# A change to a kernel

A Trainium2 kernel in Tile. Each change is traced through the code before it is run; then its result is given, and at the end why.

## The inputs

From the reference program:

~~~python
D_MODEL = 1024
BATCH = 1
SEQ = 4096
DEPTH = 1
N_MIXERS = 4
EPS = 1e-6
NEG = -1e30
BIG = 1e30
T5_BUCKETS = 32
T5_MAX_DIST = 128
ATTN_HEADS = 16
HEAD_DIM = D_MODEL // ATTN_HEADS
KV_HEADS = 4
GQA = ATTN_HEADS // KV_HEADS
Q_BLOCK = 128
SWA_WINDOW = 128
RWKV_HEAD = 64
RWKV_HEADS = D_MODEL // RWKV_HEAD
RWKV_LORA_W = 64
RWKV_LORA_A = 64
RWKV_GN_EPS = 64e-5
NSA_CMP_LEN = 32
NSA_CMP_STRIDE = 16
NSA_CMP_HIDDEN = 128
NSA_SEL_LEN = 64
NSA_TOPK = 16
NSA_WINDOW = 512
NSA_SEL_QCHUNK = 64
LRU_WIDTH = 1280
LRU_BLOCKS = 16
LRU_BLOCK = LRU_WIDTH // LRU_BLOCKS
LRU_C = 8.0
CONV_WIDTH = 4
kernel_name = "hybrid_swa_rwkv7_nsa_rglru_trunk"
~~~

The reference program's inputs, by name, type and shape:

~~~text
x: float32 [1, 4096, 1024]
t5_table: float32 [32, 16]
norm_g: float32 [1, 1024]
final_g: float32 [1024]
a_w_in: float32 [1, 1024, 2560]
a_sinks: float32 [1, 16]
a_w_out: float32 [1, 1024, 1024]
b_mu: float32 [0, 6, 1024]
b_w_in: float32 [0, 1024, 4096]
b_w0: float32 [0, 1024]
b_w1: float32 [0, 1024, 64]
b_w2: float32 [0, 64, 1024]
b_a0: float32 [0, 1024]
b_a1: float32 [0, 1024, 64]
b_a2: float32 [0, 64, 1024]
b_k_k: float32 [0, 1024]
b_k_a: float32 [0, 1024]
b_r_k: float32 [0, 16, 64]
b_lnx_w: float32 [0, 1024]
b_lnx_b: float32 [0, 1024]
b_w_out: float32 [0, 1024, 1024]
c_w_in: float32 [0, 1024, 3632]
c_cmp_pos_k: float32 [0, 32, 64]
c_cmp_k_w1: float32 [0, 2048, 128]
c_cmp_k_w2: float32 [0, 128, 64]
c_cmp_pos_v: float32 [0, 32, 64]
c_cmp_v_w1: float32 [0, 2048, 128]
c_cmp_v_w2: float32 [0, 128, 64]
c_w_out: float32 [0, 1024, 1024]
d_w_in: float32 [0, 1024, 2560]
d_conv_w: float32 [0, 4, 1280]
d_conv_b: float32 [0, 1280]
d_gate_a_w: float32 [0, 16, 80, 80]
d_gate_a_b: float32 [0, 1280]
d_gate_x_w: float32 [0, 16, 80, 80]
d_gate_x_b: float32 [0, 1280]
d_lambda: float32 [0, 1280]
d_w_out: float32 [0, 1280, 1024]
~~~

## The kernel

This version passes the check below.

~~~python
import math
from contextlib import ExitStack
import numpy as np
import concourse.bass as bass
import concourse.tile as tile
from concourse import mybir
from concourse._compat import with_exitstack
F32 = mybir.dt.float32
F16 = mybir.dt.float16
I32 = mybir.dt.int32
AF = mybir.ActivationFunctionType
OP = mybir.AluOpType
AX = mybir.AxisListType
T = 4096
D = 1024
H = 16
G = 4
HD = 64
P = 128
KC = D // P
TB = 256
NTB = T // TB
WIN = 128
BUCKETS = 32
MAX_DIST = 128
EPS = 1e-6
BIG = 1e34
SX = 2.0 ** 6
SW = 2.0 ** 6
SQ = 2.0 ** 4
SP = 2.0 ** 10
SY = 2.0 ** 2
SO = 2.0 ** 8
PROJ = SX * SW
SCORE = SQ * SQ * math.sqrt(HD)
YS = SY / (SQ * SP * 2.0 * PROJ)
def one_hot_buckets():
    exact = BUCKETS // 2
    hot = np.zeros((BUCKETS, 2 * WIN), np.float32)
    for y in range(2 * WIN):
        d = (WIN - 1 - y) % WIN
        b = d
        if d >= exact:
            b = exact + int(math.log(d / exact) / math.log(MAX_DIST / exact) * (BUCKETS - exact))
            b = min(b, BUCKETS - 1)
        hot[b, y] = 1.0
    return hot
@with_exitstack
def tile_swa_block(ctx, tc, x, xt, t5, norm_g, final_g, w_q, w_kv, w_z, sinks, w_out, hot, out):
    nc = tc.nc
    NQ, NKV = H * HD, G * HD
    const = ctx.enter_context(tc.tile_pool(name="const", bufs=1))
    work = ctx.enter_context(tc.tile_pool(name="work", bufs=1))
    start = ExitStack()
    ramp = start.enter_context(tc.tile_pool(name="ramp", bufs=1))
    pools = {}
    def open_attn():
        start.close()
        pools["attn"] = ctx.enter_context(tc.tile_pool(name="attn", bufs=1, reuse_waits="tile"))
    def atile(shape, dt, tag, bufs):
        return pools["attn"].tile(shape, dt, tag=tag, name=tag, bufs=bufs)
    psum = ctx.enter_context(tc.tile_pool(name="psum", bufs=1, space=bass.MemoryType.PSUM))
    dram = ctx.enter_context(tc.tile_pool(name="dram", bufs=1, space=bass.MemoryType.DRAM))
    def ps(tag, bufs=1, shape=(P, 512), dt=F32):
        return psum.tile(list(shape), dt, tag=tag, name=tag, bufs=bufs)
    gs = const.tile([P, KC], F32, name="gs")
    mhalf = const.tile([P, 1], F32, name="mhalf")
    nc.vector.memset(mhalf, -0.5)
    warm = const.tile([P, 1], F32, name="warm")
    nc.scalar.activation(warm, mhalf, AF.Square)
    xin, xf = {}, {}
    def load_xin(tb):
        xi = work.tile([P, 2, D], F32, tag="xin", name="xin", bufs=1)
        for t in range(2):
            xin[tb, t] = xi[:, t, :]
            r0 = tb * TB + t * P
            nc.sync.dma_start(xin[tb, t], x[r0:r0 + P, :])
    def load_xf(tb):
        for i in range(2):
            xf[tb, i] = work.tile([P, 4, TB], F32, tag="xf", name="xf", bufs=2)
            nc.sync.dma_start(xf[tb, i], xt[tb, :, 4 * i:4 * i + 4, :])
    def load_kv(kc):
        st = work.tile([P, 512], F32, tag=("q00", "q01", "q10", "q11", "z00", "z01", "z10", "z11")[kc], name="wst",
                       bufs=1)
        nc.sync.dma_start(st, w_kv[kc * P:(kc + 1) * P, :])
        return st
    load_xin(0)
    load_xf(0)
    nc.scalar.dma_start(gs, norm_g.rearrange("(c p) -> p c", p=P))
    kv = [load_kv(kc) for kc in range(KC)]
    th = const.tile([BUCKETS, H], F32, name="th")
    nc.scalar.dma_start(th, t5)
    hb = work.tile([BUCKETS, 2 * WIN], F32, tag="mc", name="hb", bufs=4)
    nc.scalar.dma_start(hb, hot)
    s1 = const.tile([P, H], F32, name="s1")
    nc.scalar.dma_start(s1, bass.AP(tensor=sinks.tensor, offset=sinks.offset, ap=[[0, P], [1, H]]))
    ORDER = (("11", "X"), ("s1", "Z"), ("s2", "X"), ("12", "W"), ("s3", "X"), ("s4", "Z"), ("22", "X"))
    LEFT = ("11", "s1", "s2", "12", "s3", "s4", "22")
    RIGHT = ("11", "t1", "t2", "21", "t3", "22", "t4")
    PLAIN = {"q": 2, "z": 3, "o": 3}
    POOLED = ("22",)
    BLOCKS = ("11", "12", "21", "22")
    STATIC = 90
    ZBLOCKS = (7, 9, 2, 3)
    OBLOCKS = (16, 16, 24, 33)
    PAIRS_BY = {0: (1, 4, 2, 3), 1: (2, 2, 2, 1), 2: (3, 1, 0, 2)}
    QSUMS_IN, FIFTH_IN, SPREAD_IN, XLOAD = 5, 12, 8, 6
    SUMS = {"q": (14, 19, 25, 38), "z": (41, 52, 53, 55), "o": (60, 69, 73, 76)}
    FIFTH = 5
    HOME = {"11": 0, "21": 1, "22": 2, "12": 3}
    wq = [const.tile([P, 4, 2, 512], F16, name=f"wq{n}") for n in range(4)]
    wkv = const.tile([P, KC, 2, 512], F16, name="wkv")
    wqs = {n: dram.tile([P, 4, 2, 512], F16, name=f"wqs{n}") for n in (1, 2, 4, 5, 6)}
    wzs = {n: dram.tile([P, 4, 2, 512], F16, name=f"wzs{n}") for n in set(LEFT) | set(BLOCKS)}
    wos = {n: dram.tile([P, 4, 2, 512], F16, name=f"wos{n}") for n in set(RIGHT) | set(BLOCKS)}
    stored = {}
    def store(where, w, c=None):
        stored[id(where)] = stored.get(id(where), 0) + (4 if c is None else 1)
        nc.scalar.dma_start(where if c is None else where[:, c], w)
    def split(hi, lo, f, scale):
        nc.scalar.activation(hi, f, AF.Copy, scale=scale)
        nc.vector.scalar_tensor_tensor(lo, f, scale, hi, op0=OP.mult, op1=OP.subtract)
    def split_pool(hi, lo, f, scale):
        nc.gpsimd.tensor_tensor(f, f, scale.to_broadcast([P, 512]), op=OP.mult)
        nc.gpsimd.tensor_copy(hi, f)
        nc.gpsimd.tensor_tensor(lo, f, hi, op=OP.subtract)
    def load_pair(w, c, st):
        for j in range(2):
            nc.sync.dma_start(st[:, j, :], w[(4 * j + c) * P:(4 * j + c + 1) * P, :])
        return st
    def factor(name, left, st):
        def blk(i, j):
            return st[:, j - 1, (i - 1) * 512:i * 512] if left else st[:, i - 1, (j - 1) * 512:j * 512]
        if name[0] not in "st":
            return blk(int(name[0]), int(name[1]))
        dst, l, r, op = {"s1": ((2, 1), (2, 1), (2, 2), OP.add), "s2": ((1, 1), (2, 1), (1, 1), OP.subtract),
                         "s3": ((2, 2), (2, 2), (1, 1), OP.subtract), "s4": ((1, 2), (1, 2), (1, 1), OP.subtract),
                         "t1": ((1, 2), (1, 2), (1, 1), OP.subtract), "t2": ((2, 2), (2, 2), (1, 2), OP.subtract),
                         "t3": ((1, 1), (2, 2), (1, 1), OP.subtract), "t4": ((2, 1), (2, 1), (2, 2), OP.subtract)}[name]
        nc.gpsimd.tensor_tensor(blk(*dst), blk(*l), blk(*r), op=op)
        return blk(*dst)
    def g_of(name, left, c):
        return gs[:, 4 * int(name[1]) - 4 + c:4 * int(name[1]) - 3 + c] if left else SO
    def to_dram(where, c, f, scale):
        w = work.tile([P, 2, 512], F16, tag="op", name="wsp", bufs=4)
        split(w[:, 0], w[:, 1], f, scale)
        store(where, w, c)
    def plain_q(name, c, st):
        w = wq[HOME[name]]
        split(w[:, c, 0], w[:, c, 1], factor(name, True, st), g_of(name, True, c))
    def plain_z(name, raw):
        w = work.tile([P, 4, 2, 512], F16, tag="ws", name="ws", bufs=4)
        for c in range(4):
            (split_pool if name in POOLED else split)(w[:, c, 0], w[:, c, 1], factor(name, True, raw[c]),
                                                      g_of(name, True, c))
        WS["z", name] = w
        store(wzs[name], w)
    def plain_o(c):
        st = load_pair(w_out, c, atile([P, 2, D], F32, "r", 1))
        for name in BLOCKS:
            to_dram(wos[name], c, factor(name, False, st), SO)
    def sums(s, w, c, left, to):
        keep = []
        def load():
            keep.append(load_pair(w, c, work.tile([P, 2, D], F32, tag="stage", name="wst", bufs=1)))
        def scale(j):
            nc.scalar.activation(keep[0][:, j, :], keep[0][:, j, :], AF.Copy, scale=gs[:, 4 * j + c:4 * j + c + 1])
        at("load", s, load)
        if left:
            for j in range(2):
                at("high", s + 3, scale, j)
        for i, (n, name) in enumerate((n, name) for n, name in enumerate(LEFT if left else RIGHT) if name[0] in "st"):
            at("sum", s + 4 + i // 2, lambda name=name: keep.append(factor(name, left, keep[0])))
            at_split(s + 5 + i // 2, lambda n=n, name=name, i=i: to(s + 5 + i // 2, n, name, c, keep[1 + i]))
    def sum_to(s, where, c, f, scale):
        w = work.tile([P, 2, 512], F16, tag="wsp", name="wsp", bufs=3)
        nc.scalar.activation(w[:, 0], f, AF.Copy, scale=scale)
        at("turn", s + 1, lambda: store(where, w, c))
        return lambda: nc.vector.scalar_tensor_tensor(w[:, 1], f, scale, w[:, 0], op0=OP.mult, op1=OP.subtract)
    def sum_q(s, n, name, c, f):
        return sum_to(s, wqs[n], c, f, 1.0)
    def sum_z(s, n, name, c, f):
        return sum_to(s, wzs[name], c, f, 1.0)
    def sum_o(s, n, name, c, f):
        return sum_to(s, wos[name], c, f, SO)
    ji = work.tile([P, 512], I32, tag="mc", name="ji", bufs=4)[:, :P]
    nc.gpsimd.iota(ji, pattern=[[1, P]], base=0, channel_multiplier=-1)
    ident = const.tile([P, P], F32, name="ident")
    nc.vector.tensor_scalar(ident, ji, 0.0, None, op0=OP.is_equal)
    own_m = const.tile([P, P], F16, name="own_m")
    nc.vector.tensor_scalar(own_m, ji, 0.0, None, op0=OP.is_ge)
    ij = work.tile([P, 512], I32, tag="mc", name="ij", bufs=4)[:, :HD]
    for a in range(2):
        nc.gpsimd.iota(ij[a * HD:(a + 1) * HD], pattern=[[-1, HD]], base=0, channel_multiplier=1)
    sel = const.tile([P, HD], I32, name="sel")
    nc.vector.tensor_scalar(sel, ij, 0.0, None, op0=OP.is_ge)
    pre = work.tile([P, 4, P], F32, tag="xt4", name="pre", bufs=1)
    nc.vector.memset(pre[:, 0, HD:], -BIG)
    nc.vector.memset(pre[:, 1, :HD], 0.0)
    for r in range(2):
        nc.vector.tensor_scalar(pre[:, r, r * HD:(r + 1) * HD], ij, 0.0, -BIG, op0=OP.is_lt, op1=OP.mult)
    nc.vector.tensor_scalar(gs, gs, SW, None, op0=OP.mult)
    xs = {}
    sq = {}
    def x_square(tb, t):
        sq[tb, t] = work.tile([P, 1], F32, tag="rs", name="rs", bufs=2)
        nc.scalar.activation(xin[tb, t], xin[tb, t], AF.Square, accum_out=sq[tb, t])
    def power(s, scale, eps, tag):
        ms = work.tile([P, 1], F32, tag=tag + "ms", name="ms", bufs=2)
        nc.vector.tensor_scalar(ms, s, scale, eps, op0=OP.mult, op1=OP.add)
        rr = work.tile([P, 1], F32, tag=tag + "rr", name="rr", bufs=2)
        nc.gpsimd.tensor_tensor(rr, ms, mhalf, op=OP.pow)
        return rr
    def x_factor(tb):
        for t in range(2):
            xs[tb, t] = power(sq.pop((tb, t)), 1.0 / (D * SX * SX), EPS / (SX * SX), "x")
    rows = {}
    def x_row(tb):
        p = ps("tp", 2)[:, 0:TB]
        for t in range(2):
            nc.tensor.transpose(p[:, t * P:(t + 1) * P], xs[tb, t].to_broadcast([P, P]), ident)
        rows[tb] = p
    def x_scale(tb, i):
        f = xf[tb, i]
        nc.vector.tensor_tensor(f, f, rows[tb][:, None, :].to_broadcast([P, 4, TB]), op=OP.mult)
    XB, XS = {}, {}
    def x_split(tb, i):
        d = work.tile([P, 4, 2, TB], F16, tag=f"xb{i}", name="xb", bufs=1)
        nc.scalar.activation(d[:, :, 0, :], xf[tb, i], AF.Copy)
        XB[tb, i] = d
        return lambda: nc.vector.tensor_tensor(d[:, :, 1, :], xf[tb, i], d[:, :, 0, :], op=OP.subtract)
    def x_blk(tb, i, j):
        return xf[tb, i - 1][:, :, (j - 1) * P:j * P]
    SUM = {"t1": ((1, 2), (1, 2), (1, 1)), "t2": ((1, 2), (2, 2), (1, 2)),
           "t3": ((1, 1), (1, 2), (1, 1)), "t4": ((2, 1), (2, 1), (1, 2))}
    def x_sum(tb, n):
        dst, l, r = (x_blk(tb, *b) for b in SUM[n])
        nc.gpsimd.tensor_tensor(dst, l, r, op=OP.subtract)
    def x_sum_split(tb, n):
        s = x_blk(tb, *SUM[n][0])
        d = work.tile([P, 4, 2, P], F16, tag=f"x{n}", name="xs", bufs=1)
        nc.scalar.activation(d[:, :, 0, :], s, AF.Copy)
        XS[tb, n] = d
        return lambda: nc.vector.tensor_tensor(d[:, :, 1, :], s, d[:, :, 0, :], op=OP.subtract)
    PASSES = ((0, 0), (0, 1), (1, 0))
    def right_x(tb, name, kc, xi):
        if name[0] == "t":
            return XS[tb, name][:, kc, xi, :]
        i, t = int(name[0]) - 1, int(name[1]) - 1
        return XB[tb, i][:, kc, xi, t * P:(t + 1) * P]
    WS = {}
    def load_s(key, name, src):
        assert stored[id(src)] == 4, name
        WS[key, name] = work.tile([P, 4, 2, 512], F16, tag="ws", name="ws", bufs=4)
        nc.sync.dma_start(WS[key, name], src)
    def stream(key, name):
        return lambda kc, wi: WS[key, name][:, kc, wi, :]
    def left_q(name):
        n = LEFT.index(name)
        return (lambda kc, wi: wq[n][:, kc, wi, :]) if n < len(wq) else stream("q", name)
    def load_fifth():
        w = work.tile([P, 4, 2, 512], F16, tag="stage", name="wq4", bufs=1)
        assert stored[id(wqs[4])] == 4
        nc.sync.dma_start(w, wqs[4])
        wq.append(w)
    def load_q(n):
        assert stored[id(wqs[n])] == 4, n
        nc.sync.dma_start(wq[n], wqs[n])
    def left_q_plain(name):
        return lambda kc, wi: wq[HOME[name]][:, kc, wi, :]
    def left_z(name):
        return stream("z", name)
    def product_t(tb, left, right, p, place, fresh):
        for c in range(4):
            k = 0
            for kc in range(4):
                for wi, xi in PASSES:
                    nc.tensor.matmul(place(p, c), left(kc, wi)[:, c * P:(c + 1) * P], right_x(tb, right, kc, xi),
                                     start=fresh and c == 0 and k == 0, stop=c == 3 and k == 11,
                                     skip_group_check=not fresh)
                    k += 1
    def place_q(p, c):
        return p.rearrange("p (b s c i) -> p b c s i", b=2, s=2, c=2)[:, c // 2, c % 2]
    def place_z(p, c):
        return p[:, c * P:(c + 1) * P]
    def xx(tb, xi, kc):
        return XB[tb, kc // 4][:, kc % 4, xi, :]
    def proj_k(tb, gp, p):
        k = 0
        for kc in range(KC):
            for wi, xi in PASSES:
                nc.tensor.matmul(p[:, gp * TB:(gp + 1) * TB], wkv[:, kc, wi, gp * P:(gp + 1) * P], xx(tb, xi, kc),
                                 start=k == 0, stop=k == 23)
                k += 1
    Q, V, Z = {}, {}, {}
    K = const.tile([P, 2, 2, 2, P + TB], F16, name="K")
    nc.vector.memset(K[:, :, :, :, TB:], 0.0)
    def copy_m(p, scale):
        m = work.tile([P, 512], F32, tag="mc", name="mc", bufs=4)
        nc.scalar.activation(m, p, AF.Copy, scale=scale)
        return m
    def add_m(p, m):
        c = work.tile([P, 512], F32, tag="cc", name="cc", bufs=2)
        nc.vector.tensor_tensor(c, p, m, op=OP.add)
        return c
    def add_mm(a, b):
        c = work.tile([P, 512], F32, tag="cc", name="cc", bufs=2)
        nc.gpsimd.tensor_tensor(c, a, b, op=OP.add)
        return c
    def done_q(tb, gp, t, f):
        q = work.tile([P, 2, 512], F16, tag=f"q{gp}{t}", name="q", bufs=1)
        half = [slice(e * HD, (e + 1) * HD) for e in range(2)]
        for e in range(2):
            nc.scalar.activation(q[half[e], e], f[half[e]], AF.Copy, scale=SQ / PROJ)
        Q[tb, gp, t] = q
        def low():
            for e in range(2):
                nc.vector.scalar_tensor_tensor(q[half[1 - e], e], f[half[e]], SQ / PROJ, q[half[e], e], op0=OP.mult,
                                               op1=OP.subtract)
        return low
    keys_of = []
    def shift_k(tb):
        keys_of.clear()
        nc.vector.tensor_copy(K[:, :, :, :, 0:P], K[:, :, :, :, TB:])
    def evac_k(tb, p):
        keys_of.append(tb)
        pv = p.rearrange("p (g t) -> p g t", g=2)
        half = [slice(e * HD, (e + 1) * HD) for e in range(2)]
        for e in range(2):
            nc.scalar.activation(K[half[e], e, 0, :, P:], pv[half[e]], AF.Copy, scale=SQ / PROJ)
        for e in range(2):
            nc.vector.scalar_tensor_tensor(K[half[e], e, 1, :, P:], pv[half[e]], SQ / PROJ, K[half[e], e, 0, :, P:],
                                           op0=OP.mult, op1=OP.subtract)
        for e in range(2):
            nc.scalar.activation(K[half[1 - e], e, 0, :, P:], K[half[e], e, 0, :, P:], AF.Copy)
        def low():
            for e in range(2):
                nc.vector.tensor_copy(K[half[1 - e], e, 1, :, P:], K[half[e], e, 1, :, P:])
        return low
    def first_kv():
        pk, pv = bank(("k", 0), "a"), bank(("v", 0), "b")
        n = 0
        for kc in range(KC):
            for wi, xi in PASSES:
                for a in range(2):
                    nc.tensor.matmul(pk[:, a * TB:(a + 1) * TB], wkv[:, kc, wi, a * P:(a + 1) * P], xx(0, xi, kc),
                                     start=n == 0, stop=n == 47)
                    nc.tensor.matmul(pv[:, a * TB:(a + 1) * TB], xx(0, xi, kc)[:, a * P:(a + 1) * P],
                                     wkv[:, kc, wi, NKV:], start=n == 0, stop=n == 47)
                    n += 1
    def proj_v(tb, t, p):
        k = 0
        for kc in range(KC):
            for wi, xi in PASSES:
                nc.tensor.matmul(p[:, t * TB:(t + 1) * TB], xx(tb, xi, kc)[:, t * P:(t + 1) * P],
                                 wkv[:, kc, wi, NKV:], start=k == 0, stop=k == 23)
                k += 1
    VF, DV = {}, {}
    DF = {}
    def evac_v(tb, p):
        v = work.tile([P, 2, 2, NKV], F16, tag="v", name="v", bufs=2)
        V[tb] = v
        pv = p.rearrange("p (t f) -> p t f", t=2)
        f = work.tile([P, 2, NKV], F32, tag="vf", name="vf", bufs=2)
        VF[tb] = f
        nc.scalar.activation(f, pv, AF.Copy, scale=SQ / PROJ)
        nc.scalar.activation(v[:, :, 0, :], pv, AF.Copy, scale=SQ / PROJ)
        return lambda: nc.vector.tensor_tensor(v[:, :, 1, :], f, v[:, :, 0, :], op=OP.subtract)
    def diff_v(tb):
        f = VF[tb]
        d = work.tile([P, 2, NKV], F32, tag="mc", name="df", bufs=4)
        if tb:
            nc.gpsimd.tensor_tensor(d[:, 0], f[:, 0], VF[tb - 1][:, 1], op=OP.subtract)
        else:
            nc.gpsimd.tensor_copy(d[:, 0], f[:, 0])
        nc.gpsimd.tensor_tensor(d[:, 1], f[:, 1], f[:, 0], op=OP.subtract)
        DF[tb] = d
    def split_dv(tb):
        d = DF.pop(tb)
        dv = work.tile([P, 2, 2, NKV], F16, tag="dv", name="dv", bufs=1)
        DV[tb] = dv
        nc.scalar.activation(dv[:, :, 0, :], d, AF.Copy)
        return lambda: nc.vector.tensor_tensor(dv[:, :, 1, :], d, dv[:, :, 0, :], op=OP.subtract)
    def done_z(tb, gp, t, f):
        z = work.tile([P, 512], F32, tag=f"z{gp}{t}", name="z", bufs=1)
        nc.scalar.activation(z, f, AF.Tanh, scale=0.5 / PROJ)
        Z[tb, gp, t] = z
        return lambda: nc.vector.scalar_tensor_tensor(z, z, 1.0, f, op0=OP.add, op1=OP.mult)
    bias = const.tile([P, H // 2, HD + P], F32, name="bias")
    sink = const.tile([P, G, 2, 2], F32, name="sink")
    gf = const.tile([P, D], F32, name="gf")
    def bias_rows():
        pe = ps("tp", 2)
        nc.tensor.matmul(pe[:H, :2 * WIN], th, hb, start=True, stop=True)
        return pe
    def make_bias(pe):
        row = work.tile([H, 2 * WIN], F32, tag="cc", name="row", bufs=2)
        nc.vector.tensor_scalar(row, pe[:H, :2 * WIN], SCORE, None, op0=OP.mult)
        COPIES = 16
        scr = dram.tile([H, COPIES, 2 * WIN], F32, name="scr")
        nc.sync.dma_start(scr, row[:, None, :].to_broadcast([H, COPIES, 2 * WIN]))
        def spread():
            for e in range(2):
                for i in range(0, HD, COPIES):
                    src = bass.AP(tensor=scr.tensor, offset=scr.offset + e * COPIES * 2 * WIN + HD - 1 - i,
                                  ap=[[2 * WIN - 1, COPIES], [2 * COPIES * 2 * WIN, H // 2], [1, HD + P]])
                    nc.sync.dma_start(bias[e * HD + i:e * HD + i + COPIES], src)
        s4 = s1.rearrange("p (g c e) -> p g c e", g=G, c=2)
        for e in range(2):
            for r in range(2):
                nc.vector.tensor_scalar(sink[e * HD:(e + 1) * HD, :, r, :], s4[e * HD:(e + 1) * HD, :, :, e], -1.0,
                                        None, op0=OP.mult)
        return spread
    class Pair:
        def __init__(self, tb, gp, t):
            self.tb, self.gp, self.t = tb, gp, t
            self.first = tb == 0 and t == 0
            self.s, self.pt, self.pm, self.c = {}, {}, {}, None
            self.steps = [0, 0]
        def step(self, e, n):
            assert self.steps[e] == n, (self.tb, self.gp, self.t, e, n)
            self.steps[e] = n + 1
        def scores(self, e):
            for r in range(2):
                self.half(e, r)
        def half(self, e, r):
            assert keys_of == [self.tb]
            q = Q[self.tb, self.gp, self.t]
            s = ps("s", 2, (P, 2, 256))
            for hp in range(2):
                lhs = q[:, e, (2 * hp + r) * P:(2 * hp + r + 1) * P]
                for hl in range(2):
                    k = K[:, e, hl, self.gp]
                    if r == 0:
                        rhs = k[:, self.t * P:self.t * P + 3 * HD]
                    else:
                        a = k[:, self.t * P + 3 * HD:self.t * P + 4 * HD]
                        rhs = bass.AP(tensor=a.tensor, offset=a.offset, ap=[a.ap[0], [-HD, 3], [1, HD]])
                    nc.tensor.matmul(s[:, hp, 0:3 * HD], lhs, rhs, start=hl == 0, stop=hl == 1)
            self.s[e, r] = s
        def post(self, e):
            self.step(e, 0)
            g = 2 * self.gp + e
            if not self.c:
                self.c = atile([P, 8, P + 1], F32, "c", 2)
                self.m = work.tile([P, 8], F32, tag="m", name="m", bufs=3)
                self.l = work.tile([P, 8], F32, tag="l", name="l", bufs=3)
                sk = sink[:, 2 * self.gp:2 * self.gp + 2].rearrange("p g r c -> p (g r c)")
                nc.gpsimd.tensor_copy(self.c[:, :, P], sk)
            for r in range(2):
                s = self.s.pop((e, r))
                dst, src = s[:, :, 0:HD], s[:, :, 2 * HD:3 * HD]
                if r:
                    dst, src = src, dst
                nc.vector.copy_predicated(dst, sel[:, None, :].to_broadcast([P, 2, HD]), src)
                for hp in range(2):
                    u = 4 * e + 2 * r + hp
                    b = bias[:, 2 * g + hp, (1 - r) * HD:(1 - r) * HD + P]
                    sv = s[:, hp, r * HD:r * HD + P]
                    cu = self.c[:, u, :P]
                    if self.first:
                        nc.vector.tensor_tensor(cu, sv, b, op=OP.add)
                        sv, b = cu, pre[:, r, :]
                    nc.vector.tensor_tensor_reduce(out=cu, in0=sv, in1=b, scale=-1.0 / SCORE,
                                                   scalar=sink[:, g, r, hp:hp + 1], op0=OP.add, op1=OP.min,
                                                   accum_out=self.m[:, u:u + 1])
        def exps(self, e):
            self.step(e, 1)
            for u in range(4 * e, 4 * e + 4):
                cu = self.c[:, u, :]
                nc.scalar.activation(cu, cu, AF.Exp, bias=self.m[:, u:u + 1], scale=-1.0,
                                     accum_out=self.l[:, u:u + 1])
        def normalise(self, e):
            self.step(e, 2)
            rl = work.tile([P, 4], F32, tag="rl", name="rl", bufs=3)
            nc.vector.reciprocal(rl, self.l[:, 4 * e:4 * e + 4])
            cu = self.c[:, 4 * e:4 * e + 4, :P]
            nc.vector.tensor_tensor(cu, cu, rl[:, :, None].to_broadcast([P, 4, P]), op=OP.mult)
        def turn(self, e):
            self.step(e, 3)
            p = ps("tp", 2)
            pv = p.rearrange("p (h q) -> p h q", h=4)
            for u in range(4):
                r, hp = divmod(u, 2)
                nc.tensor.transpose(pv[:, 2 * hp:2 * hp + 2, r * HD:(r + 1) * HD], self.c[:, 4 * e + u, :P], ident)
            w = atile([P, 2, 512], F16, f"pt{e}", 1)
            m = atile([P, 2, 512], F16, f"pm{e}", 1)
            self.pt[e], self.pm[e] = w, m
            nc.scalar.activation(w[:, 0], p, AF.Copy, scale=SP)
            def low():
                nc.vector.scalar_tensor_tensor(w[:, 1], p, SP, w[:, 0], op0=OP.mult, op1=OP.subtract)
                nc.vector.tensor_tensor(m.rearrange("p l (h q) -> p (l h) q", h=4),
                                        w.rearrange("p l (h q) -> p (l h) q", h=4),
                                        own_m[:, None, :].to_broadcast([P, 8, P]), op=OP.mult)
            return low
        def values(self):
            o = ps("o")
            tb, t = self.tb, self.t
            if self.first:
                todo = [(self.pm, V[tb], 0)]
            else:
                todo = [(self.pt, V[tb] if t else V[tb - 1], 1 - t), (self.pm, DV[tb], t)]
            n = 3 * len(todo)
            k = 0
            for w, v, vt in todo:
                for vi, pi in PASSES:
                    for e in range(2):
                        g = 2 * self.gp + e
                        nc.tensor.matmul(o[e * HD:(e + 1) * HD, :], v[:, vt, vi, g * HD:(g + 1) * HD], w[e][:, pi],
                                         start=k == 0, stop=k == n - 1)
                    k += 1
            self.o = o
        def gate(self):
            y = atile([P, 512], F32, f"y{self.gp}{self.t}", 1)
            nc.vector.scalar_tensor_tensor(y, self.o, YS, Z[self.tb, self.gp, self.t], op0=OP.mult, op1=OP.mult)
            Y[self.tb, self.t, self.gp] = y
    Y = {}
    R = {}
    def load_r(tb):
        r = (atile([P, 2, D], F32, "r", 1) if tb < NTB - 1 else
             work.tile([P, 2, D], F32, tag="xin", name="xin", bufs=1))
        for t in range(2):
            R[tb, t] = r[:, t, :]
            r0 = tb * TB + t * P
            nc.sync.dma_start(R[tb, t], x[r0:r0 + P, :])
    YO = {}
    YSUM = {"s1": ((1, 0), (1, 0), (1, 1), OP.add), "s2": ((1, 0), (1, 0), (0, 0), OP.subtract),
            "s4": ((0, 1), (0, 1), (1, 0), OP.subtract), "s3": ((1, 0), (1, 1), (1, 0), OP.subtract)}
    def sum_y(tb, name):
        dst, l, r, op = YSUM[name]
        nc.gpsimd.tensor_tensor(Y[(tb, *dst)], Y[(tb, *l)], Y[(tb, *r)], op=op)
    def split_y(tb, name):
        s = Y[(tb, *YSUM[name][0])] if name in YSUM else Y[tb, int(name[0]) - 1, int(name[1]) - 1]
        YO[tb, name] = work.tile([P, 2, 512], F16, tag="op", name="yo", bufs=4)
        yo = YO[tb, name]
        nc.scalar.activation(yo[:, 0], s, AF.Copy)
        return lambda: nc.vector.tensor_tensor(yo[:, 1], s, yo[:, 0], op=OP.subtract)
    def product_o(tb, left, right, p, fresh):
        k = 0
        for c in range(4):
            for wi, yi in PASSES:
                nc.tensor.matmul(p, YO[tb, left][:, yi, c * P:(c + 1) * P], right(c, wi), start=fresh and k == 0,
                                 stop=k == 11, skip_group_check=not fresh)
                k += 1
    def res(tb, t, eh):
        return R[tb, t][:, eh * 512:(eh + 1) * 512]
    CS = 1.0 / (SY * SO)
    def add_p(tb, t, eh, p):
        r = res(tb, t, eh)
        nc.vector.scalar_tensor_tensor(r, p, CS, r, op0=OP.mult, op1=OP.add)
    def add_c(tb, t, eh, m):
        r = res(tb, t, eh)
        nc.gpsimd.tensor_tensor(r, r, m, op=OP.add)
    def out_square(tb, t):
        junk = work.tile([P, D], F16, tag="op", name="junk", bufs=4)
        sq["o", tb, t] = work.tile([P, 1], F32, tag="ss", name="ss", bufs=2)
        nc.scalar.activation(junk, R[tb, t], AF.Square, accum_out=sq["o", tb, t])
    def out_factor(tb, t):
        R[tb, t, "rr"] = power(sq.pop(("o", tb, t)), 1.0 / D, EPS, "o")
    def out_store(tb, t):
        r = R[tb, t]
        nc.vector.scalar_tensor_tensor(r, r, R[tb, t, "rr"], gf, op0=OP.mult, op1=OP.mult)
        r0 = tb * TB + t * P
        nc.sync.dma_start(out[r0:r0 + P, :], r)
    def end_half(tb, t, eh):
        r = res(tb, t, eh)
        junk = work.tile([P, 512], F16, tag="op", name="junk", bufs=4)
        s = work.tile([P, 1], F32, tag="rs", name="es", bufs=2)
        nc.scalar.activation(junk, r, AF.Square, accum_out=s)
        if eh == 0:
            ms = work.tile([P, 1], F32, tag="oms", name="ms", bufs=2)
            nc.vector.tensor_scalar(ms, s, 1.0 / D, EPS, op0=OP.mult, op1=OP.add)
            R["ms", t] = ms
        else:
            ms = work.tile([P, 1], F32, tag="xms", name="ms", bufs=2)
            nc.vector.scalar_tensor_tensor(ms, s, 1.0 / D, R["ms", t], op0=OP.mult, op1=OP.add)
            rr = work.tile([P, 1], F32, tag="orr", name="rr", bufs=2)
            nc.gpsimd.tensor_tensor(rr, ms, mhalf, op=OP.pow)
            R["rr", t] = rr
        nc.vector.tensor_tensor(r, r, gf[:, eh * 512:(eh + 1) * 512], op=OP.mult)
    def end_store(tb, t):
        rr = R["rr", t]
        r0 = tb * TB + t * P
        a, b = res(tb, t, 0), res(tb, t, 1)
        nc.vector.tensor_scalar(a, a, rr, None, op0=OP.mult)
        nc.scalar.activation(b, b, AF.Copy, scale=rr)
        nc.sync.dma_start(out[r0:r0 + P, 0:512], a)
        nc.sync.dma_start(out[r0:r0 + P, 512:], b)
    SLOTS = 25
    total = SLOTS * (NTB + 1) + 30
    PHASES = ("bank", "attn", "sum", "norm", "turn", "high", "move", "low", "soft", "load", "main", "scores")
    work_of = [{n: [] for n in PHASES} for _ in range(total)]
    def at(phase, s, f, *a):
        work_of[s][phase].append(lambda: f(*a))
    def at_two(first, second, s, f, *a):
        rest = []
        at(first, s, lambda: rest.append(f(*a)))
        at(second, s, lambda: rest[0]())
    def at_split(s, f, *a):
        at_two("high", "low", s, f, *a)
    banks = {}
    def bank(key, name):
        banks[key] = ps(f"p{name}")
        return banks[key]
    def filler(slots, key, name, f, evac):
        at("main", slots[0], lambda: f(0, bank(key, name)))
        at("main", slots[1], lambda: f(1, banks[key]))
        at_two("bank", "low", slots[1] + 1, lambda: evac(banks[key]))
    def chain(slots, key, names, f, steps, last_low):
        def go(n):
            b = "XZW".index(ORDER[n][1])
            p = bank((key, b), names[b]) if n in (0, 1, 3) else banks[key, b]
            f(n, p)
        for n, s in enumerate(slots):
            at("main", s, go, n)
            def empty(n=n):
                return steps[n](banks[key, "XZW".index(ORDER[n][1])])
            if n == 6 and last_low:
                at_two("bank", "low", s + 1, empty)
            else:
                at("bank", s + 1, empty)
    def chain_t(S, tb, key, names, left, place, done):
        keep = {}
        k = key
        def copy(name):
            return lambda p: keep.update({name: copy_m(p, 1.0)})
        def add(name, m):
            return lambda p: keep.update({name: add_m(p, keep[m])})
        steps = [copy("m1"), copy("m5"), copy("u2"), add("11", "m1"), copy("u3"), add("12", "u2"),
                 lambda p: done(tb, 1, 0, p)]
        chain(S[k], (key, tb), names,
              lambda n, p: product_t(tb, left(LEFT[n]), RIGHT[n], p, place, n in (0, 1, 3)), steps, True)
        at("sum", S[k + "p22"], lambda: keep.update({"22": add_mm(keep["u3"], keep["m5"])}))
        for gp, t in ((0, 0), (0, 1), (1, 1)):
            at_split(S[f"{k}s{gp + 1}{t + 1}"], lambda gp=gp, t=t: done(tb, gp, t, keep[f"{gp + 1}{t + 1}"]))
    def plain(slots, key, names, f, done):
        for b, (i, j) in enumerate(((1, 1), (1, 2), (2, 1), (2, 2))):
            def go(k, b=b, i=i, j=j):
                if k == 1:
                    bank((key, b), names[b])
                f(i, j, k, banks[key, b], k == 1)
            for k in (1, 2):
                at("main", slots[2 * b + k - 1], go, k)
            def empty(b=b, i=i, j=j):
                return done(i - 1, j - 1, banks[key, b]) or (lambda: None)
            at_two("bank", "low", slots[2 * b + 1] + 1, empty)
    def plain_t(slots, tb, key, names, left, place, done):
        plain(slots, (key, tb), names,
              lambda i, j, k, p, fresh: product_t(tb, left(f"{i}{k}"), f"{k}{j}", p, place, fresh),
              lambda gp, t, p: done(tb, gp, t, p))
    STEADY = {
        "q": (0, 1, 3, 5, 6, 4, 9), "k": (7, 8), "v": (10, 12), "z": (11, 13, 14, 15, 17, 16, 20),
        "o": (43, 44, 46, 48, 49, 47, 52),
        "qplain": (0, 1, 2, 3, 4, 5, 6, 6), "zplain": (11, 13, 14, 15, 16, 17, 20, 20),
        "oplain": (43, 44, 46, 47, 48, 49, 50, 50),
        "qp22": 9, "qs11": 7, "qs12": 6, "qs22": 15, "vd": 14, "dv": 18,
        "zp22": 20, "zs11": 18, "zs12": 29, "zs22": 26,
        "op": (50, 48, 49, 55), "on": (52, 56), "om": (54, 58), "os": (58, 61), "res": 40,
        "ysum": {"s1": 41, "s2": 43, "s4": 44, "s3": 46},
        "ysplit": {"11": 40, "s1": 42, "12": 41, "s2": 44, "s4": 45, "s3": 47, "22": 49},
        "yplain": {"11": 40, "12": 41, "21": 44, "22": 45},
        "pairs": {(0, 0): (10, 11, 14, 20, 22, 12, 13, 17, 18, 20, 25, 27),
                  (1, 0): (16, 17, 21, 22, 27, 18, 21, 23, 24, 26, 29, 31),
                  (0, 1): (22, 23, 25, 26, 33, 24, 25, 28, 29, 32, 36, 38),
                  (1, 1): (26, 28, 30, 35, 37, 29, 30, 33, 35, 37, 39, 40)},
        "xload": 5, "xq": (11, 11), "xm": 12, "xr": 13, "xscale": (14, 14), "xsplit": (16, 19),
        "xsum": {"t1": 17, "t2": 22, "t3": 26, "t4": 27},
        "xsumsplit": {"t1": 19, "t2": 24, "t3": 29, "t4": 28},
    }
    SHORT = (1, 2, 2, 4, 6, 2, 3, 3, 5, 7, 8, 9)
    def moved(pairs, by):
        return {p: tuple(s + d for s in v) for (p, v), d in zip(pairs.items(), by)}
    FIRST = dict(STEADY, k=(0, 1), v=(2, 3), qplain=(4, 5, 6, 7, 8, 9, 10, 10), vd=5, dv=6,
                 zplain=(11, 12, 13, 14, 15, 16, 17, 17), xload=XLOAD)
    LAST_PAIRS = (11, 14, 17, 20)
    LAST_V, LAST_DV, LAST_Z12, LAST_ZP, LAST_Z22 = 17, 18, 19, 21, 23
    LAST_O = (24, 30, 26, 30, 34, 35, 31, 35)
    LAST_Y = (21, 24, 27, 29)
    LAST = dict(STEADY, vd=LAST_V, dv=LAST_DV, zs12=LAST_Z12, zp22=LAST_ZP, zs22=LAST_Z22,
                pairs={p: tuple(s + d for d in SHORT) for p, s in zip(STEADY["pairs"], LAST_PAIRS)},
                oplain=LAST_O, yplain=dict(zip(BLOCKS, LAST_Y)), res=25)
    PLAIN_X = dict(xsplit=(21, 22), xsum={"t1": 22, "t2": 24, "t3": 26, "t4": 27},
                   xsumsplit={"t1": 23, "t2": 25, "t3": 29, "t4": 28})
    NEXT_TO_LAST = dict(STEADY, op=(49, 48, 47, 51), on=(50, 54), om=(51, 55), os=(52, 56))
    def block(tb):
        s0 = SLOTS * tb
        plan = {0: FIRST, NTB - 2: NEXT_TO_LAST, NTB - 1: LAST}.get(tb, STEADY)
        def there(v):
            if isinstance(v, dict):
                return {k: there(a) for k, a in v.items()}
            return tuple(s0 + s for s in v) if isinstance(v, tuple) else s0 + v
        isplain = {n: tb < m for n, m in PLAIN.items()}
        last = tb == NTB - 1
        isplain["o"] |= last
        if tb in PAIRS_BY:
            plan = dict(plan, pairs=moved(plan["pairs"], PAIRS_BY[tb]))
        if isplain["z"]:
            plan = dict(plan, **PLAIN_X)
        S = {k: there(v) for k, v in plan.items()}
        if isplain["q"]:
            plain_t(S["qplain"], tb, "q", "cabc" if tb == 0 else "abca", left_q_plain, place_q, done_q)
        else:
            for n in range(4 if tb < FIFTH else 5, 7):
                at("load", S["q"][n] - 4, load_s, "q", LEFT[n], wqs[n])
            chain_t(S, tb, "q", "abc", left_q, place_q, done_q)
        if tb:
            at("attn", S["k"][1], shift_k, tb)
            filler(S["k"], ("k", tb), "b", lambda a, p: proj_k(tb, a, p), lambda p: evac_k(tb, p))
            filler(S["v"], ("v", tb), "c", lambda a, p: proj_v(tb, a, p), lambda p: evac_v(tb, p))
        at("sum", S["vd"], diff_v, tb)
        at_split(S["dv"], split_dv, tb)
        if isplain["z"]:
            slots = S["zplain"]
            for b, s in zip(BLOCKS, (slots[0] - 4, slots[0] - 3, slots[4] - 4, slots[5] - 4)):
                if tb:
                    at("load", s, load_s, "z", b, wzs[b])
            plain_t(slots, tb, "z", "abca" if tb == 0 else "baba", left_z, place_z, done_z)
        else:
            for n, s in enumerate(S["z"]):
                at("load", s - 4, load_s, "z", LEFT[n], wzs[LEFT[n]])
            chain_t(S, tb, "z", "bac", left_z, place_z, done_z)
        for (gp, t), (sc0, po0, ex0, no0, tu0, sc1, po1, ex1, no1, tu1, va, ga) in S["pairs"].items():
            pr = Pair(tb, gp, t)
            for e, (sc, po, ex, no, tu) in enumerate(((sc0, po0, ex0, no0, tu0), (sc1, po1, ex1, no1, tu1))):
                at("scores", sc, pr.scores, e)
                at("attn", po, pr.post, e)
                at("soft", ex, pr.exps, e)
                at("norm", no, pr.normalise, e)
                at_two("turn", "low", tu, pr.turn, e)
            at("attn", va, pr.values)
            at("attn", ga, pr.gate)
        if isplain["o"]:
            slots = S["oplain"]
            for s, n, b in sorted((s, n, ("11", "21", "12", "22")[n % 4]) for n, s in enumerate(slots)):
                at("load", s - 4, load_s, ("o", n), b, wos[b])
            for b, s in S["yplain"].items():
                at_split(s, split_y, tb, b)
            plain(slots, ("o", tb), "bacb" if last else "cbac" if tb + 1 < PLAIN["z"] else "cabc",
                  lambda i, j, k, p, fresh: product_o(tb, f"{i}{k}", stream(("o", 4 * i + 2 * j + k - 7), f"{k}{j}"), p,
                                                      fresh),
                  lambda t, eh, p: (add_p(tb, t, eh, p), end_half(tb, t, eh) if last else None)[1])
        else:
            for n, s in enumerate(S["o"]):
                at("load", s - 4, load_s, "o", RIGHT[n], wos[RIGHT[n]])
            for n, s in S["ysum"].items():
                at("sum", s, sum_y, tb, n)
            for n, s in S["ysplit"].items():
                at_split(s, split_y, tb, n)
            keep = {}
            def copy(name):
                return lambda p: keep.update({name: copy_m(p, CS)})
            steps = [copy(0), copy(1), copy(2), lambda p: add_p(tb, 0, 0, p), copy(3), lambda p: add_p(tb, 0, 1, p),
                     lambda p: add_p(tb, 1, 0, p)]
            chain(S["o"], ("o", tb), "cab", lambda n, p: product_o(tb, LEFT[n], stream("o", RIGHT[n]), p, n in (0, 1, 3)),
                  steps, False)
            for i, (t, eh) in enumerate(((0, 0), (1, 1), (0, 1), (1, 1))):
                at("sum", S["op"][i], lambda i=i, t=t, eh=eh: add_c(tb, t, eh, keep[i]))
        at("load", S["res"], load_r, tb)
        for t in range(2):
            if last:
                at("soft", S["oplain"][4 * t + 3] + 1, end_store, tb, t)
                continue
            at("soft", S["on"][t], out_square, tb, t)
            at("attn", S["om"][t], out_factor, tb, t)
            at("move", S["os"][t], out_store, tb, t)
        if tb + 1 < NTB:
            at("load", S["xload"], load_xin, tb + 1)
            at("load", S["xload"], load_xf, tb + 1)
            for t in range(2):
                at("soft", S["xq"][t], x_square, tb + 1, t)
            at("attn", S["xm"], x_factor, tb + 1)
            at("attn", S["xr"], x_row, tb + 1)
            for i in range(2):
                at("move", S["xscale"][i], x_scale, tb + 1, i)
                at_split(S["xsplit"][i], x_split, tb + 1, i)
            if tb + 1 >= min(PLAIN["q"], PLAIN["z"]):
                for n in SUM:
                    at("sum", S["xsum"][n], x_sum, tb + 1, n)
                    at_split(S["xsumsplit"][n], x_sum_split, tb + 1, n)
    for tb in range(NTB):
        block(tb)
    raw = {}
    def split_kv(kc):
        split(wkv[:, kc, 0], wkv[:, kc, 1], kv[kc], gs[:, kc:kc + 1])
    def opening():
        shift_k(0)
        for t in range(2):
            x_square(0, t)
        x_factor(0)
        split_kv(0)
        x_row(0)
        for i in range(2):
            x_scale(0, i)
        low = x_split(0, 0)
        split_kv(1)
        low()
        low = x_split(0, 1)
        split_kv(2)
        low()
        rows = bias_rows()
        for kc in range(3, KC):
            split_kv(kc)
        first_kv()
        spread = make_bias(rows)
        for c in range(4):
            st = (work.tile([P, 2, D], F32, tag="ws", name="wst", bufs=4) if c < 3 else
                  ramp.tile([P, 2, D], F32, tag="raw3", name="wst", bufs=1))
            raw["q", c] = load_pair(w_q, c, st)
        spread()
        for c in range(3):
            raw["z", c] = load_pair(w_z, c, ramp.tile([P, 2, D], F32, tag=f"raw{c}", name="wst", bufs=1))
        for name in BLOCKS[:2]:
            for c in range(4):
                plain_q(name, c, raw["q", c])
        low_k, low_v = evac_k(0, banks["k", 0]), evac_v(0, banks["v", 0])
        low_k()
        low_v()
        for name in BLOCKS[2:]:
            for c in range(4):
                plain_q(name, c, raw["q", c])
    ENGINES = {mybir.EngineType.PE, mybir.EngineType.Activation, mybir.EngineType.DVE, mybir.EngineType.Pool}
    with tc.manual_schedule(engines=ENGINES):
        opening()
    raw["z", 3] = load_pair(w_z, 3, ramp.tile([P, 2, D], F32, tag="raw3", name="wst", bufs=1))
    for n, name in enumerate(BLOCKS):
        at("move", ZBLOCKS[n], lambda name=name: plain_z(name, [raw["z", c] for c in range(4)]))
    work_of[12]["bank"].insert(0, open_attn)
    at("load", 12, lambda: nc.sync.dma_start(gf, bass.AP(tensor=final_g.tensor, offset=final_g.offset,
                                                         ap=[[0, P], [1, D]])))
    stored[id(wqs[6])] = 4
    at("load", 12, lambda: nc.sync.dma_start(wqs[6], wq[HOME["22"]]))
    for c in range(4):
        at("move", OBLOCKS[c], plain_o, c)
        sums(SUMS["q"][c], w_q, c, True, sum_q)
        sums(SUMS["z"][c], w_z, c, True, sum_z)
        sums(SUMS["o"][c], w_out, c, False, sum_o)
    for n in (1, 2):
        at("load", SLOTS * PLAIN["q"] - QSUMS_IN + n, load_q, n)
    at("load", SLOTS * FIFTH - FIFTH_IN, load_fifth)
    def emit(slots):
        for s in slots:
            for n in PHASES:
                for f in work_of[s][n]:
                    f()
    with tc.manual_schedule(engines={mybir.EngineType.PE}):
        emit(range(20))
    emit(range(20, STATIC))
    with tc.manual_schedule(engines=ENGINES):
        emit(range(STATIC, total))
def kernel(**inputs):
    import concourse.bacc as bacc
    from concourse.bass_utils import run_bass_kernel_spmd
    nc = bacc.Bacc("TRN2", target_bir_lowering=False, num_devices=1, dynamic_dma_scratch_size=1024)
    arrays, args = {}, []
    def give(name, a):
        a = np.ascontiguousarray(a)
        arrays[name] = a
        args.append(nc.dram_tensor(name, a.shape, mybir.dt.from_np(a.dtype), kind="ExternalInput").ap())
    def rows(a):
        return np.asarray(a, np.float32)
    x = rows(inputs["x"]).reshape(T, D)
    w = rows(inputs["a_w_in"]).reshape(D, -1)
    nq, nkv = H * HD, G * HD
    def heads(a):
        return a.reshape(D, 2, 2, H // G, HD).transpose(0, 1, 3, 2, 4).reshape(D, nq)
    give("in_x", x)
    give("in_xt", x.reshape(NTB, TB, KC, P).transpose(0, 3, 2, 1))
    for n in ("t5_table", "norm_g", "final_g"):
        give(f"in_{n}", rows(inputs[n]).reshape(-1) if n != "t5_table" else rows(inputs[n]))
    give("in_wq", heads(w[:, :nq]))
    give("in_wkv", w[:, nq:nq + 2 * nkv])
    give("in_wz", heads(w[:, nq + 2 * nkv:]))
    give("in_a_sinks", rows(inputs["a_sinks"]).reshape(H))
    give("in_wo", rows(inputs["a_w_out"]).reshape(2, 2, H // G, HD, D).transpose(0, 2, 1, 3, 4).reshape(nq, D))
    give("in_hot", one_hot_buckets())
    args.append(nc.dram_tensor("out_0", (T, D), F32, kind="ExternalOutput").ap())
    with tile.TileContext(nc, schedule_with_timeline_sim=True) as tc:
        tile_swa_block(tc, *args)
    r = run_bass_kernel_spmd(nc, [arrays], core_ids=[0])
    return np.asarray(r.results[0]["out_0"]).reshape(1, T, D)
~~~

## The check

Each version is built for the chip and then run in the instruction-level simulator with its race detector on. The run must end, and the outputs must be finite and agree with the reference within bounds. A version can fail by a data race, a semaphore race, a deadlock, NaN or inf, wrong values, a read of memory that it has not written, or a refusal by the build. The simulator fills memory that was never written with NaN and refuses most reads of bytes that still belong to an earlier tile. Tile gives a tile its slot at its first write; tiles of one tag take their slots in the order in which the code first writes them, while other ready work may be reordered; a deadlock over slots is found when the kernel is built.

## Change 1, to the kernel above

~~~diff
--- before.py
+++ after.py
@@ -63,6 +63,11 @@
     dram = ctx.enter_context(tc.tile_pool(name="dram", bufs=1, space=bass.MemoryType.DRAM))
     def ps(tag, bufs=1, shape=(P, 512), dt=F32):
         return psum.tile(list(shape), dt, tag=tag, name=tag, bufs=bufs)
+    MERGED = 4
+    turns = []
+    def turn_bank(tb):
+        turns.append(0)
+        return ps("tp" if tb >= MERGED or len(turns) % 2 else "tq")
     gs = const.tile([P, KC], F32, name="gs")
     mhalf = const.tile([P, 1], F32, name="mhalf")
     nc.vector.memset(mhalf, -0.5)
@@ -216,7 +221,7 @@
             xs[tb, t] = power(sq.pop((tb, t)), 1.0 / (D * SX * SX), EPS / (SX * SX), "x")
     rows = {}
     def x_row(tb):
-        p = ps("tp", 2)[:, 0:TB]
+        p = turn_bank(tb)[:, 0:TB]
         for t in range(2):
             nc.tensor.transpose(p[:, t * P:(t + 1) * P], xs[tb, t].to_broadcast([P, P]), ident)
         rows[tb] = p
@@ -390,7 +395,7 @@
     sink = const.tile([P, G, 2, 2], F32, name="sink")
     gf = const.tile([P, D], F32, name="gf")
     def bias_rows():
-        pe = ps("tp", 2)
+        pe = turn_bank(0)
         nc.tensor.matmul(pe[:H, :2 * WIN], th, hb, start=True, stop=True)
         return pe
     def make_bias(pe):
@@ -415,6 +420,7 @@
         def __init__(self, tb, gp, t):
             self.tb, self.gp, self.t = tb, gp, t
             self.first = tb == 0 and t == 0
+            self.second = tb >= MERGED and gp == 1
             self.s, self.pt, self.pm, self.c = {}, {}, {}, None
             self.steps = [0, 0]
         def step(self, e, n):
@@ -478,13 +484,17 @@
             nc.vector.tensor_tensor(cu, cu, rl[:, :, None].to_broadcast([P, 4, P]), op=OP.mult)
         def turn(self, e):
             self.step(e, 3)
-            p = ps("tp", 2)
+            p = turn_bank(self.tb)
             pv = p.rearrange("p (h q) -> p h q", h=4)
             for u in range(4):
                 r, hp = divmod(u, 2)
                 nc.tensor.transpose(pv[:, 2 * hp:2 * hp + 2, r * HD:(r + 1) * HD], self.c[:, 4 * e + u, :P], ident)
-            w = atile([P, 2, 512], F16, f"pt{e}", 1)
-            m = atile([P, 2, 512], F16, f"pm{e}", 1)
+            if self.second:
+                w = work.tile([P, 2, 512], F16, tag="wsp", name="pt", bufs=3)
+                m = work.tile([P, 2, 512], F16, tag="xt4" if self.pm else "wsp", name="pm", bufs=1 if self.pm else 3)
+            else:
+                w = atile([P, 2, 512], F16, f"pt{e}", 1)
+                m = atile([P, 2, 512], F16, f"pm{e}", 1)
             self.pt[e], self.pm[e] = w, m
             nc.scalar.activation(w[:, 0], p, AF.Copy, scale=SP)
             def low():
@@ -494,7 +504,7 @@
                                         own_m[:, None, :].to_broadcast([P, 8, P]), op=OP.mult)
             return low
         def values(self):
-            o = ps("o")
+            o = ps("tq" if self.second else "o")
             tb, t = self.tb, self.t
             if self.first:
                 todo = [(self.pm, V[tb], 0)]
@@ -667,6 +677,7 @@
         "xsum": {"t1": 17, "t2": 22, "t3": 26, "t4": 27},
         "xsumsplit": {"t1": 19, "t2": 24, "t3": 29, "t4": 28},
     }
+    VA0, GA0, VA1, GA1, TN, TN1, T0, T1, XR, G1 = 29, 30, 39, 40, 35, 35, 37, 36, 13, 0
     SHORT = (1, 2, 2, 4, 6, 2, 3, 3, 5, 7, 8, 9)
     def moved(pairs, by):
         return {p: tuple(s + d for s in v) for (p, v), d in zip(pairs.items(), by)}
@@ -681,6 +692,12 @@
                 oplain=LAST_O, yplain=dict(zip(BLOCKS, LAST_Y)), res=25)
     PLAIN_X = dict(xsplit=(21, 22), xsum={"t1": 22, "t2": 24, "t3": 26, "t4": 27},
                    xsumsplit={"t1": 23, "t2": 25, "t3": 29, "t4": 28})
+    BY_TWO = {
+        "pairs": {(0, 0): (10, 11, 14, 20, 22, 12, 13, 17, 18, 20, VA0, GA0),
+                  (1, 0): (16, 17, 21, 22, 27, 18, 21, 23, 24, 25, VA0, GA0 + G1),
+                  (0, 1): (22, 23, 25, 26, 33, 24, 25, 28, 29, 31, VA1, GA1),
+                  (1, 1): (26, 28, 30, TN, T0, 29, 30, 33, TN1, T1, VA1, GA1 + G1)},
+        "xr": XR, "xscale": (XR + 1, XR + 1)}
     NEXT_TO_LAST = dict(STEADY, op=(49, 48, 47, 51), on=(50, 54), om=(51, 55), os=(52, 56))
     def block(tb):
         s0 = SLOTS * tb
@@ -692,6 +709,8 @@
         isplain = {n: tb < m for n, m in PLAIN.items()}
         last = tb == NTB - 1
         isplain["o"] |= last
+        if MERGED <= tb < NTB - 1:
+            plan = dict(plan, **BY_TWO)
         if tb in PAIRS_BY:
             plan = dict(plan, pairs=moved(plan["pairs"], PAIRS_BY[tb]))
         if isplain["z"]:
~~~

### Trace

1. The diff in order.
- `turn_bank(tb)`: a call counter picks PSUM tag "tp" or new tag "tq", one buffer each; for tb >= 4 always "tp".
- `x_row`, `bias_rows`, `turn`: take their bank from `turn_bank` instead of `ps("tp", 2)`.
- `self.second`: true for tb >= 4 and gp == 1.
- `turn`: second pairs take pt/pm from work tags "wsp" (3 buffers) and "xt4" (1 buffer).
- `values`: second pairs use bank "tq" instead of "o".
- Constants and `BY_TWO`: new pair slots, xr = 13, xscale = (14, 14), for tb 4 to 14.

2. Space. The old PSUM tags were tp x2, s x2, o, pa, pb, pc, which is 8 banks. The new ones are tp, tq, s x2, o, pa, pb, pc: 8 again, each one 2 KiB bank, filling the 8 banks that the Trainium skill's PSUM page gives. In SBUF, `[P, 2, 512]` F16 is 2048 bytes per partition. "wsp" already holds that shape with bufs=3, and "xt4" was made by `pre`, `[P, 4, P]` F32, also 2048 bytes. Nothing grows.

3. Parity of `turn_bank` before tb 4. In emission order: #1 `x_row(0)` tp, #2 `bias_rows` tq, #3 `x_row(1)` at slot 13 tp. tb 0 with shifts (1,4,2,3) turns at 21, 23, 30, 31, 34, 35 (#4 to #9), `x_row(2)` at 38 is #10 (tq), then 40, 40 are #11 and #12. tb 1 turns at 47, 49, 53, 54, 59, 60 (#13 to #18). `x_row(3)` at 63 is #19 (tp), and the two turns in slot 63 are #20 (tq) and #21 (tp).

4. Can #21 lock with `x_row(3)`? #21 needs tp while `rows[3]` is read until `x_scale` at 64. That slot range is emitted by `emit(range(20, STATIC))`, outside any manual schedule. `x_scale(3, i)` needs only `xf` and the row bank, nothing that follows #21. The transposes of #21 wait, `x_scale` runs, the tile is released. No cycle.

5. The forced tag at the boundary. tb 2 with shifts (3,1,0,2) turns at 73, 75, 77, 78, 82, 83 (#22 to #27), so #27 is tp. `x_row(4)` at slot 88 is #28, even, yet forced to tp because 4 >= MERGED. Its predecessor #27 is read last by `low` in slot 83, so tp is free. Then tb 2's last turns in slot 89 are #29 (tp) and #30 (tq), and `x_scale(4, i)` comes in slot 89's "move", after "turn". Does #29 wait on something behind it? `x_scale` uses `xf[4, i]` and `rows[4]` only, on VectorE; it does not depend on #29. The slots are still below STATIC = 90, so other ready work may pass. The wait is only a delay.

6. tb 3 on the manual side: turns at 95, 97, 101, 102, 107, 108 are #31 to #36, and slot 112 has #37 (tp) and #38 (tq). No tb >= 4 call comes between, so the two turns of slot 112 have different banks. `x_row(5)` at 113 "attn" takes tp after #37's `low` at 112.

7. Bank tp alone for tb 4 to 14. Relative turn slots are (0,0) 22, 20; (1,0) 27, 25; (0,1) 33, 31; (1,1) 37, 36. Modulo 25: 22, 20, 2, 0, 8, 6, 12, 11. All differ, and each turn is read out by `low` in its own slot. `x_row` at 13 follows the turn of 12 and is released by `x_scale` at 14; the next turn is at 20. For tb 15, LAST_PAIRS plus SHORT gives 17, 18, 20, 21, 23, 24, 26, 27; tb 14's leftovers fall at 8, 6, 12, 11. No overlap.

8. Bank tq as an output bank. #38 is read last at slot 112; the first second pair writes it at 100 + 29 = 129 and `gate` reads it at 130. The next is 139/140, then 154. For tb 15, 22/23 and 28/29. Bank "o" has 29/30 and 39/40. Each gate precedes the next write. In `values` the two halves write partitions 0-63 and 64-127, different quadrants; the Trainium skill's PSUM page has `first_mm` clear only the bank on the quadrants written, so the halves do not clear each other.

9. The borrowed tags. In `sums` the last "wsp" use is from s = 76: split at 82, store at 83. tb 4's first turn of a second pair is (1,0) e=1 at 125. Is the `if self.pm` choice right when e=1 comes first? At 125 `self.pm` is empty: w and m take two "wsp" buffers. At 127 e=0 sees a non-empty dict: w takes the third, m takes "xt4". `values` at 129 frees all four; (1,1) turns at 136 and 137. tb 15: 395, 396, values at 397, next turn 401. `pre` is read only by `self.first`, in tb 0, so "xt4" is long free. w is written whole by the Copy and `low`, and m whole by the multiply, before `values`.

10. Later reads moved by `BY_TWO`. gp 0: pt0/pt1 are held from 20/22 until 29, then rewritten at 31/33 until 39; next block 45. "dv": written at 18, read until 39, rewritten at 43. V[tb-1] is read by t = 0 at 29; V[tb+1] takes its slot at 38. Z is gated by 40 and first rewritten at 43. tb 14 to 15: values by 389, DV rewritten at 393, Z at 393, pt at 392. All orders hold.

11. Y. The (0,1) and (1,1) gates move to 40 "attn"; `sum_y` s1 reads Y[1,0] and Y[1,1] at 41. Y[0,0] is gated at 30 and split at 40. "c" has two buffers: freed at 22, 27, 33, 37, claimed at 23, 28, 36, 42. The last claim is behind the last release each time.

12. Step counters. (1,0) e=1: exps 23, normalise 24, turn 25. (0,1) e=1: 28, 29, 31. (1,1): normalise 35, 35, "norm" before turns 37 and 36. The asserts in `step` hold, and `keys_of` is unaffected because score slots are the same.

13. Weighing: the riskiest access is #29's write of tp while `rows[4]` is alive, closed by `x_scale(4, i)` depending on nothing behind that turn. The single-buffer tq is next, closed by gates at 30 and 40 before each next write. No fault was found, so the forecast is a pass.

Verdict before the run: it passes the check (chance of passing: 88 in 100).

### Result

The version deadlocked.

~~~text
DeadlockException: Deadlock detected!
Tile xf_9291 (needed by I-9292, InstDMACopy from kernel.py::86) is waiting for a slot of tag 'xf' (without tag= or offset=, a tile's tag is its name) of pool 'work' (bufs=2); all of that tag's slots are held by xf_7869, xf_7871.
Tile xin_10710 (needed by I-10711, InstDMACopy from kernel.py::82) is waiting for a slot of tag 'xin' (without tag= or offset=, a tile's tag is its name) of pool 'work' (bufs=1); all of that tag's slots are held by xin_9288.
Tile pm_8270 (needed by I-8273, InstTensorTensor from kernel.py::502) is waiting for a slot of tag 'xt4' of pool 'work' (bufs=1); all of that tag's slots are held by xs_7693.
Tile r_9900 (needed by I-9901, InstDMACopy from kernel.py::535) is waiting for a slot of tag 'r' (without tag= or offset=, a tile's tag is its name) of pool 'attn' (bufs=1); all of that tag's slots are held by r_8478.
Tile ws_8412 (needed by I-8413, InstDMACopy from kernel.py::260) is waiting for a slot of tag 'ws' (without tag= or offset=, a tile's tag is its name) of pool 'work' (bufs=4); all of that tag's slots are held by ws_8140, ws_8203, ws_8274, ws_8324.
If the tiles on a line above must be live at the same time, raise bufs= for their tag or give some of them another tag.
  line 896, in kernel: with tile.TileContext(nc, schedule_with_timeline_sim=True) as tc:
~~~

## Trying a fix

The line for tag 'xt4' is the root: pm_8270 cannot be placed while xs_7693 holds the only slot. Step 9 holds that only `pre` used the tag, but `x_sum_split` builds `tag=f"x{n}"`, which for n = "t4" is "xt4". Block 5's tile is split at 25*4 + 28 = 128 and last read by the z product at 125 + 20 = 145. Pair (1,1) of block 4 wants the slot at turn 137, and its `values` at 139 stands before product 145 in the TensorE order. The multiply on VectorE waits for 145, and 145 waits behind 139. The xf, xin, r and ws lines are loads queued behind this. The changed line `m = work.tile(... tag="xt4" ...)` set it off. The repair needs 2048 bytes free from 137 to 139. A fourth "wsp" buffer leaves SBUF too full by the declared sizes; tag "op" has this shape and is idle there. Pair (1,0) may keep "xt4": free after 120, `values` at 129.

~~~diff
--- before.py
+++ after.py
@@ -492,5 +492,6 @@
             if self.second:
                 w = work.tile([P, 2, 512], F16, tag="wsp", name="pt", bufs=3)
-                m = work.tile([P, 2, 512], F16, tag="xt4" if self.pm else "wsp", name="pm", bufs=1 if self.pm else 3)
+                tag, bufs = ("wsp", 3) if not self.pm else ("op", 4) if self.t else ("xt4", 1)
+                m = work.tile([P, 2, 512], F16, tag=tag, name="pm", bufs=bufs)
             else:
                 w = atile([P, 2, 512], F16, f"pt{e}", 1)
~~~

In steady blocks the last `junk` in "op" is at relative 31 and the next `yo` at 40, so a tile at 37 to 39 has room. In block 15 at slot 27 the count is four: block 14's `yo` 22, `yo` 12 and 21, and pm, exactly the limit. At 28 the next t4 split waits for `values` at 29, which needs nothing behind that split. SBUF totals stay the same. A second hidden slot or bank cycle is the remaining risk. Chance of passing: 85 in 100.

The patched version passed the check.

The run confirms that this `pm` on "op" removes the deadlock and that no second one was hidden; the patched version was not run on a chip. It cures the fault and gives up no part of the change, though `pm` now competes with `yo` and `junk` for four buffers. The SBUF limit on "wsp" was not tested. Pair (1,0) still uses "xt4", where the next split waits for `values`.

## Why change 1 failed

The rule is Tile's: a tile needs a free slot of its tag, as the message shows, and a slot stays held until its tile's last use. From STATIC on, `manual_schedule(engines=ENGINES)` keeps the emitted order on TensorE, so a later product cannot pass `values` to free one. The earlier passing kernel kept `pm` in attn tags of its own, "pm0" and "pm1".

On a chip. The build stops while the instructions are being ordered, so no program exists and nothing reaches a chip.

The trace in hindsight. Step 9 went wrong: "`pre` is read only by `self.first`, in tb 0, so "xt4" is long free." It assumed that `pre` was the tag's only other owner, as step 2's "was made by `pre`" already did. A literal search for "xt4" finds only `pre` and the new `pm`; expanding the formatted tag over `SUM`'s keys t1 to t4 finds the third.

Setting the z slot 20 beside the turn at 37 (12 in the next block) and `values` at 39 (14) would have closed the cycle before the run.

Step 9 also judged "wsp" by its last user in `sums`, which was the right test, but did not apply it to "xt4". Step 13 inherited the gap and ranked the PSUM banks as riskiest. Three slips changed nothing: step 11 has the (1,1) gate move to 40, where `STEADY` already had it; step 7's leftovers of tb 14 omit the (1,0) turns, which fall at 2 and 0; and step 10 swaps pt0 and pt1, since e=1, which writes pt1, turns at 20 and 31, and e=0 at 22 and 33. The patched version keeps the bank, turn and gate slots of the change, and it passed.

To carry over. When a change borrows an existing pool tag, expand every formatted tag string in that pool to find all its owners. Then compare each owner's first write and last read with the new tile's first write and last read, in the order of any engine that is scheduled by hand.
